# A change to a kernel

A Trainium2 kernel in raw Bass. Each change is traced through the code before it is run; then its result is given, and at the end why.

## The inputs

From the reference program:

~~~python
D_MODEL = 1024
BATCH = 1
SEQ = 256
DEPTH = 2
N_EVEN = (DEPTH + 1) // 2
N_ODD = DEPTH // 2
D_FF = 2816
RMS_EPS = 1e-6
ROPE_THETA = 10000.0
GLA_HEADS = 4
GLA_DK = 64
GLA_DV = 128
GLA_GATE_RANK = 16
GLA_GATE_TAU = 16.0
GLA_CHUNK = 64
POOL_WINDOWS = (2, 4, 8, 16)
POOL_GROUPS = 4
POOL_GROUP_DIM = 128
POOL_DIM = POOL_GROUPS * POOL_GROUP_DIM
ATT_HEADS = 8
ATT_KV_HEADS = 2
ATT_HEAD_DIM = 128
IDX_HEADS = 4
IDX_DIM = 64
TOPK_MAX = 256
Q_BLOCK = 128
EVEN_SIZES = (GLA_HEADS * GLA_DK, GLA_HEADS * GLA_DK, GLA_HEADS * GLA_DV, GLA_HEADS * GLA_DV, GLA_GATE_RANK, POOL_DIM)
EVEN_IN = sum(EVEN_SIZES)
EVEN_SPLITS = tuple(int(s) for s in np.cumsum(EVEN_SIZES)[:-1])
EVEN_MIX = GLA_HEADS * GLA_DV + POOL_DIM
ODD_SIZES = (ATT_HEADS * ATT_HEAD_DIM, ATT_KV_HEADS * ATT_HEAD_DIM, ATT_KV_HEADS * ATT_HEAD_DIM, IDX_HEADS * IDX_DIM, IDX_DIM, IDX_HEADS)
ODD_IN = sum(ODD_SIZES)
ODD_SPLITS = tuple(int(s) for s in np.cumsum(ODD_SIZES)[:-1])
N_MIXERS = 2
def setup_inputs(seed=0):
    out = dict(first_inputs(seed))
    for name, value in second_inputs(seed + 1).items():
        if name != "x":
            out[name + "_2"] = value
    return out
def setup_inputs(seed=0):
    import zlib
    import numpy as np
    out = dict(_drawn_inputs(seed))
    spreads = {}
    factors = {'ffn2_norm': 3.093,
     'gla_out_norm': 3.409,
     'ssm_lam_re_2': 8.0,
     'ssm_b_re_2': 2.773,
     'ssm_b_im_2': 2.67,
     'ssm_c_re_2': 2.762,
     'ssm_b_glu_2': 8.0}
    for name, (base, spread) in spreads.items():
        noise = np.random.default_rng([zlib.crc32(name.encode()), seed]).standard_normal(out[name].shape)
        drawn = base * np.exp(spread * noise) if base else spread * noise
        out[name] = __import__('jax').numpy.asarray(drawn.astype(out[name].dtype))
    for name, factor in factors.items():
        out[name] = (out[name] * factor).astype(out[name].dtype)
    return out
~~~

## The kernel

This version passes the check below. Parts that the changes do not touch are left out, as marked.

~~~python
import math
from contextlib import ExitStack
import concourse.bass as bass
import numpy as np
from concourse import mybir
F32 = mybir.dt.float32
F32R = mybir.dt.float32r
I32 = mybir.dt.int32
ALU = mybir.AluOpType
ACT = mybir.ActivationFunctionType
AX = mybir.AxisListType
P = 128
SEQ = 256
MT = SEQ // P
D = 1024
DK = D // P
D_FF = 2816
FK = D_FF // P
CB = 512
FB = CB // 2
NFB = D_FF // FB
DB = D // CB
# ... lines 23 to 26 left out
GLA_HEADS, GLA_DK, GLA_DV, GLA_CHUNK, GLA_TAU, GATE_RANK = 4, 64, 128, 64, 16.0, 16
GLA_QK = GLA_HEADS * GLA_DK
GLA_V = GLA_HEADS * GLA_DV
# ... lines 30 to 33 left out
ATT_HEADS, KV_HEADS, HD, IDX_HEADS, IDX_DIM = 8, 2, 128, 4, 64
TOPK = min(256, SEQ // 4)
ATT_K, ATT_V, ATT_QI = ATT_HEADS * HD, (ATT_HEADS + KV_HEADS) * HD, (ATT_HEADS + 2 * KV_HEADS) * HD
ATT_WI = ATT_QI + (IDX_HEADS + 1) * IDX_DIM
ODD_IN = ATT_WI + IDX_HEADS
PICKED, BARRED = -3.3e38, -3.0e38
DIFF_HEADS, DIFF_DIM, LAMBDA_INIT = 8, 64, 0.8 - 0.6 * math.exp(-0.3 * 0)
BUCKETS, MAX_DIST = 32, 128
RELN = 384
GROUPS, GCH, STATES = 64, 16, 64
NJ = GROUPS * STATES // P
TC = 128
# ... lines 46 to 49 left out
LINEAR = {
# ... lines 51 to 62 left out
STAGE_KINDS = {
# ... lines 64 to 72 left out
STAGES = ["ffna0", "even", "ffna1", "ffna2", "odd", "ffna3", "final",
          "ffnb0", "diff", "ffnb1", "ple0", "ffnb2", "ssm", "ffnb3", "ple1"]
# ... lines 75 to 81 left out
ROW_GAINS = {"even": ("gla_out_norm", (0,), GLA_V), "final": ("final_norm", (), D),
# ... lines 83 to 97 left out
    units, first, acts, dves, stage = [], {}, [0], [0], {}
    tg = nn = pre = npost = xu = gb = nf = 0
# ... lines 100 to 108 left out
        weights, pairs, in_front, behind = STAGE_KINDS[kind]
        stage[name] = dict(tg=tg, pre=nn if in_front else None, npre=pre, npost=npost, post=nn + 1 if behind else None,
                           xu=xu, gb=gb, nf=nf)
# ... lines 112 to 134 left out
    src, dst = t[:, None] % GLA_CHUNK, t[None, :] % GLA_CHUNK
# ... lines 136 to 162 left out
    steps = np.broadcast_to(np.arange(1, TC + 1, dtype=np.float32)[None], (P, TC))
# ... lines 164 to 175 left out
def build_program(nc, A, out, rel_scratch):
    units, first, acts, dves, stage, N_NORMS, X_ALL = plan()
    ctx = ExitStack()
    with ctx:
# ... lines 180 to 183 left out
        S = Sems()
        def sb(name, shape, dt=F32, where=ctx):
            return where.enter_context(nc.sbuf_tensor(name, shape, dt))
# ... lines 187 to 190 left out
            xT_hi = sb("xT_hi", [P, DK, SEQ], F32R, place)
            xT_lo = sb("xT_lo", [P, DK, SEQ], F32R, place)
# ... lines 193 to 201 left out
        trig = sb("trig", [P, 2, MT, 96])
        neg_lam = sb("neg_lam", [P, 1])
        sm_par = sb("sm_par", [P, 6, NJ])
        acc = ctx.enter_context(nc.psum_tensor("acc", [P, 2 * MT, CB], F32))
        tp = ctx.enter_context(nc.psum_tensor("tp", [P, 2, CB], F32))
        ms = ctx.enter_context(nc.psum_tensor("ms", [P, 2, CB], F32))
# ... lines 208 to 218 left out
                turns = sb("turns", [P, 2, MT, 96], F32, setup)
# ... lines 220 to 233 left out
        with ExitStack() as arena:
# ... lines 235 to 246 left out
            ev_o = sb("ev_o", [P, MT, GLA_V], F32, arena)
# ... lines 248 to 252 left out
            ev_ss = sb("ev_ss", [P, 3, MT * GLA_HEADS], F32, arena)
        with ExitStack() as arena:
            od = sb("od", [P, MT, ODD_IN], F32, arena)
# ... lines 256 to 261 stand in the diff
            od_kiT = sb("od_kiT", [P, SEQ], F32, arena)
            od_rl = sb("od_rl", [P, MT, IDX_HEADS, SEQ], F32, arena)
            od_is = sb("od_is", [P, MT, SEQ], F32, arena)
# ... lines 265 to 268 left out
            od_p = sb("od_p", [P, 2, 2, SEQ], F32, arena)
            od_pT = sb("od_pT", [P, 2, CB], F32, arena)
            od_mx = sb("od_mx", [P, 8, 2, 4], F32, arena)
        with ExitStack() as arena:
            df = sb("df", [P, MT, 3 * D], F32, arena)
            df_qT = sb("df_qT", [P, DIFF_HEADS, SEQ], F32, arena)
            df_kT = sb("df_kT", [P, DIFF_HEADS, SEQ], F32, arena)
            df_flip = sb("df_flip", [P, P], F32, arena)
            df_b = sb("df_b", [P, 2, 2, SEQ], F32, arena)
            df_p = sb("df_p", [P, 2, 2, SEQ], F32, arena)
            df_a = sb("df_a", [P, 2, SEQ], F32, arena)
            df_pT = sb("df_pT", [P, 2, SEQ], F32, arena)
            df_mx = sb("df_mx", [P, 16, 5, 2], F32, arena)
# ... lines 282 to 328 left out
        def pair(tile, k):
            return tile[:, k:k + 2, :].rearrange("p k t -> p (k t)")
        def wait_x(eng, name, cb=DB - 1):
            at = STAGES.index(name) if name else len(STAGES)
# ... lines 333 to 335 left out
            before = STAGES[at - 1]
            if stage[before]["post"] is not None or before == "final":
                eng.wait_ge(S["x_upd"], (stage[name]["xu"] if name else X_ALL) - MT * (DB - 1 - cb))
            else:
# ... lines 340 to 345 stand in the diff
            return (2 * m + hd // 2) * P
# ... lines 347 to 384 left out
        def _(pool):
# ... lines 386 to 437 left out
            def link(ins):
                steps_done[0] += 1
                ins.then_inc(S["pool_step"], 1)
                pool.wait_ge(S["pool_step"], steps_done[0])
# ... lines 442 to 508 left out
            for name in STAGES:
# ... lines 510 to 512 left out
                if name == "even":
# ... lines 514 to 523 left out
                    ]:
                        pool.dma_start(dst, src).then_inc(S["ev_landed"], 16)
                if name == "odd":
                    wait_x(pool, name)
# ... lines 528 to 533 stand in the diff
                    for hd in range(DIFF_HEADS):
                        if hd >= 2:
                            pool.wait_ge(S["df_scores"], MT * (hd - 1))
                        src = bass.AP(rel_scratch.tensor, 2 * hd * RELN, [[1, P], [RELN, 2], [1, SEQ]])
                        pool.dma_start(df_b[:, hd % 2, :, :], src).then_inc(S[f"df_bias{hd % 2}"], 16)
# ... lines 539 to 551 left out
        def _(pe):
            mm = nc.tensor.matmul
            def unit(u, b, lhs_hi, lhs_lo, i=0, per=0, per_b=0, da=0, dd=0):
                _, k, kn, _, cn = units[u]
                if k == 0 and b >= 2:
                    if acts[b - 1]:
                        pe.wait_ge(S["acc_act"], acts[b - 1] + da * i)
                    if dves[b - 1]:
                        pe.wait_ge(S["acc_dve"], dves[b - 1] + dd * i)
# ... lines 561 to 563 left out
                for kk in range(kn):
                    hi, lo = slot(w_hi, u)[:, kk, :], slot(w_lo, u)[:, kk, :]
                    for m in range(MT):
# ... lines 567 to 571 left out
                        ins = mm(o, lhs_lo[:, k + kk, toks], hi, start=False, stop=end)
                ins.then_inc(S["unit_used"], 1)
            def k_at(u):
                n = 0
# ... lines 576 to 590 stand in the diff
                loops = (full - 2) // 2 if full > 2 else 0
                for v in range(2):
                    one(u + v * n, b + v, v == 0)
                if loops:
                    with nc.tensor.Fori(0, loops) as i:
                        for v in range(2):
                            one(u + (2 + v) * n, b + 2 + v, False, i, 2 * n, 2, 2 * a, 2 * d)
                for v in range(2 + 2 * loops, len(blocks)):
                    one(u + v * n, b + v, False)
# ... lines 600 to 609 left out
            def turns_of(tg, src, ready):
                def one(kp):
                    return lambda: turn_pair(tg + kp, 0, 0, lambda j, m: src[:, m, (2 * kp + j) * P:(2 * kp + j + 1) * P],
                                             lambda: ready(kp))
                return [one(kp) for kp in range(src.shape[2] // (2 * P))]
            def turns_of_x(name):
                return turns_of(stage[name]["tg"], x, lambda kp: wait_x(pe, name, kp // 2))
            def turns_before(v, turns):
                for t in turns[0:2] if v == 0 else turns[v + 1:v + 2]:
                    t()
            def setup_rest():
# ... lines 621 to 623 left out
                turn(ms[:, 0, P:GAIN_ROWS], gain_rows[0:GAIN_ROWS - P, 1, :], GAIN_ROWS - P).then_inc(S["gains_turned"], 1)
# ... lines 625 to 630 left out
            def ffn(name):
# ... lines 632 to 635 left out
                turns = turns_of_x(name)
                def turn_h(fb, i=0):
                    count = dves[b0 + fb + 1]
# ... lines 639 to 645 stand in the diff
                    for j in range(2):
                        fb = 1 + j
                        for v in range(n):
                            if v == 2:
                                turn_h(fb - 1, i)
                            unit(u0 + fb * n + v, b0 + fb, xT_hi, xT_lo, i, 2 * n, 2, 2 * MT, 2 * MT)
                u1, b1 = u0 + NFB * n, b0 + NFB
                per_cb = len(k_groups(FK))
                for cb in range(DB):
# ... lines 655 to 660 stand in the diff
                            k_last = units[u1 + v][1] + units[u1 + v][2] - 1
                            pe.wait_ge(S["tp_lo"], tg + 4 + k_last // 2 + 1)
                        unit(u1 + cb * per_cb + v, b1 + cb, hT_hi, hT_lo)
            def emptied(b):
                pe.wait_ge(S["acc_act"], acts[b])
                pe.wait_ge(S["acc_dve"], dves[b])
# ... lines 667 to 673 stand in the diff
                    for t in range(MT):
                        ins = mm(acc[:, g // 2, (g % 2) * SEQ:(g % 2 + 1) * SEQ],
# ... lines 676 to 724 left out
                for m in range(MT):
                    for hd in range(GLA_HEADS):
                        half = slice((hd % 2) * 64, (hd % 2) * 64 + 64)
                        for c in range(2):
                            toks = slice(m * P + c * 64, m * P + c * 64 + 64)
                            at = of_head(m, hd) + c * 64
# ... lines 731 to 737 left out
                for m in range(MT):
                    for hd in range(GLA_HEADS):
                        half = slice((hd % 2) * 64, (hd % 2) * 64 + 64)
# ... lines 741 to 743 left out
                        for c in range(2):
                            if 2 * m + c:
                                ins = mm(o[c * 64:c * 64 + 64, :],
                                         ev_T[half, 2, hd // 2, m * P + c * 64:m * P + c * 64 + 64],
                                         ev_st[half, 2 * m + c - 1, hd // 2, :],
# ... lines 749 to 759 stand in the diff
                    if f >= 4:
                        pe.wait_ge(S["od_T_copied"], f - 3)
                    for j in range(2):
                        for m in range(MT):
                            dst = acc[:, bank, j * SEQ + m * P:j * SEQ + (m + 1) * P]
# ... lines 765 to 775 left out
                pe.wait_ge(S["od_roped"], 1)
# ... lines 777 to 779 left out
                for m in range(MT):
                    n = (m + 1) * P
                    if m:
                        pe.wait_ge(S["od_relu"], 2)
                    for hd in range(IDX_HEADS):
                        half = slice((hd % 2) * 64, (hd % 2) * 64 + 64)
                        ins = mm(ms[:, hd % 2, (hd // 2) * SEQ:(hd // 2) * SEQ + n],
# ... lines 787 to 802 stand in the diff
                    m = s % 2
                    pe.wait_ge(S["od_probs"], s + 1)
# ... lines 805 to 811 left out
                def values(s):
                    hp, m = s // 2, s % 2
# ... lines 814 to 817 left out
                    for j in range(2):
                        for t in range(m + 1):
                            ins = mm(tp[:, g % 2, j * SEQ + m * P:j * SEQ + (m + 1) * P],
                                     od[:, t, ATT_V + (hp // 2) * HD:ATT_V + (hp // 2 + 1) * HD],
                                     od_pT[:, s % 2, (j * (m + 1) + t) * P:(j * (m + 1) + t + 1) * P],
                                     start=(t == 0), stop=(t == m), skip_group_check=True)
# ... lines 824 to 842 stand in the diff
                        pe.wait_ge(S["df_T_copied"], f - 3)
# ... lines 844 to 848 left out
                    ins.then_inc(S["df_turned"], 1)
# ... lines 850 to 867 stand in the diff
                    m = s % 2
                    pe.wait_ge(S["df_probs"], s + 1)
# ... lines 870 to 874 left out
                def values(s):
# ... lines 876 to 879 left out
                    for t in range(m + 1):
                        ins = mm(ms[:, hd % 2, m * P:(m + 1) * P], df_pT[:, s % 2, t * P:(t + 1) * P],
                                 df[:, t, 2 * D + hd * P:2 * D + (hd + 1) * P],
                                 start=(t == 0), stop=(t == m), skip_group_check=True)
                    ins.then_inc(S["df_out"], 1)
# ... lines 885 to 893 stand in the diff
                values(steps - 1)
                linear("w_o", xT_hi, xT_lo, [tg + 4 + v + 1 for v in range(4)],
                       turns_of(tg + 4, df_o, lambda kp: pe.wait_ge(S["df_normed"], 1)))
            def ple(name):
# ... lines 898 to 904 stand in the diff
            def ssm(name):
                st = stage[name]
# ... lines 907 to 971 left out
        def _(act):
            f = nc.scalar.activation
            def split(u, i=0, per=0):
# ... lines 975 to 979 left out
                f(flat(w_hi, u), flat(raw, u), ACT.Copy).then_inc(S["w_rounded"], 1)
            def pair_hi(tg, dst, i=0, per=0, gains=None, base=0):
                act.wait_ge(S["tp_full"], tg + 1 + per * i)
                bank = tp[:, tg % 2, :]
                if gains is None:
                    f(dst, bank, ACT.Copy).then_inc(S["tp_hi"], 1)
                elif gains == "same":
                    f(dst, bank, ACT.Copy, scale=gT[:, base:base + 1]).then_inc(S["tp_hi"], 1)
                else:
                    for j in range(2):
# ... lines 990 to 997 stand in the diff
                            base=gain_row(name) + 2 * kp)
            def norm_in_front(name):
                st = stage[name]
# ... lines 1001 to 1007 left out
            def norm_behind(name, half):
                st = stage[name]
# ... lines 1010 to 1022 stand in the diff
                def evac(blk, b, used):
# ... lines 1024 to 1026 left out
                    f(dst[:, 0, blk * CB:blk * CB + cn], acc[:, 2 * (b % 2), 0:cn], ACT.Copy,
                      scale=rstd[:, nn, 0:1]).then_inc(S["acc_act"], 1)
                return evac
            def squares_behind(nn):
                def evac(blk, b, used):
                    act.wait_ge(S["unit_used"], used)
                    if blk:
                        act.wait_ge(S["acc_act"], acts[b])
                    for m in range(MT):
                        f(ms[:, m, :], acc[:, 2 * (b % 2) + m, :], ACT.Square, scale=D ** -0.5,
                          accum_out=ss[:, nn, m, blk:blk + 1]).then_inc(S["acc_act"], 1)
# ... lines 1038 to 1062 left out
            def ffn(name):
# ... lines 1064 to 1072 left out
                def silus(fb, i=0):
# ... lines 1074 to 1076 left out
                    for m in range(MT):
                        f(silu[:, fb % 2, m, :], acc[:, 2 * ((b0 + fb) % 2) + m, 0:FB], ACT.Silu,
                          scale=rstd[:, nn, m:m + 1]).then_inc(S["acc_act"], 1)
                def turn(fb, i=0, per=0):
# ... lines 1081 to 1083 left out
                    if fb:
                        dst = hT_hi[:, bass.ds(2 * (fb - 1) + 4 * i, 2), :] if per else hT_hi[:, 2 * (fb - 1):2 * fb, :]
# ... lines 1086 to 1096 left out
                n = len(k_groups(FK))
                for cb in range(DB):
# ... lines 1099 to 1104 stand in the diff
                                norm_behind(name, True)
                        split(u1 + cb * n + v + RING)
                        if name == STAGES[0] and cb * n + v < len(setup_steps):
# ... lines 1108 to 1110 left out
            def ssm_trig(g):
# ... lines 1112 to 1116 left out
                f(sm_cos[:, js, :], sm_cos[:, js, :], ACT.Sin, scale=-SAFE_TURN, bias=math.pi / 2).then_inc(S["sm_trig"], 1)
            def even(name):
# ... lines 1119 to 1137 left out
                for e, (bank, sign) in enumerate([(0, 1.0), (0, -1.0), (1, 1.0), (2, 1.0)]):
                    act.wait_ge(S["ev_summed"], bank + 1)
                    f(ev_e[:, e, :, :].rearrange("p m c -> p (m c)"), acc[:, bank, :], ACT.Exp,
                      scale=sign).then_inc(S["ev_exp"], 1)
                act.wait_ge(S["ev_summed"], 4)
                f(ev_dec[:, :, :].rearrange("p a b -> p (a b)"), ms[:, 0, 0:8], ACT.Exp).then_inc(S["ev_exp"], 1)
                for e in range(3):
                    act.wait_ge(S["ev_turned"], e + 1)
                    f(ev_T[:, e, :, :].rearrange("p h t -> p (h t)"), acc[:, e, :], ACT.Copy).then_inc(S["ev_T_copied"], 1)
# ... lines 1147 to 1156 left out
                    ins.then_inc(S["ev_squared"], 1)
                act.wait_ge(S["ev_squared"], MT)
# ... lines 1159 to 1165 stand in the diff
                hi_x(name)
                norm_in_front(name)
                linear("odd_in", front(od, nn))
# ... lines 1169 to 1171 left out
                def copy(k):
                    act.wait_ge(S["od_turned"], k + 1)
                    n = dsts[k].shape[1]
                    f(dsts[k], acc[:, k % 4, 0:n], ACT.Copy).then_inc(S["od_T_copied"], 1)
                copy(0)
                copy(1)
                for m in range(MT):
                    act.wait_ge(S["od_logits"], m + 1)
                    n = (m + 1) * P
                    for hp in range(2):
                        f(od_rl[:, m, :, :].rearrange("p (a b) s -> p a b s", b=2)[:, :, hp, 0:n],
                          ms[:, hp, :].rearrange("p (h s) -> p h s", h=2)[:, :, 0:n], ACT.Relu,
                          scale=IDX_DIM ** -0.5 * IDX_HEADS ** -0.5).then_inc(S["od_relu"], 1)
# ... lines 1185 to 1193 left out
                def copy_probs(s):
                    n = 2 * (s % 2 + 1) * P
                    act.wait_ge(S["od_pT_turned"], s + 1)
                    f(od_pT[:, s % 2, 0:n], acc[:, 2 + s % 2, 0:n], ACT.Copy).then_inc(S["od_pT_copied"], 1)
                for s in range(8):
                    exps(s)
                    if s:
                        copy_probs(s - 1)
                    if s >= 3 and s % 2:
# ... lines 1203 to 1209 stand in the diff
                hi_x(name)
                norm_in_front(name)
                linear("qkv", front(df, nn))
                for k in range(8):
                    act.wait_ge(S["df_turned"], k + 1)
                    f(pair(df_qT if k < 4 else df_kT, 2 * (k % 4)), acc[:, k % 4, :], ACT.Copy).then_inc(S["df_T_copied"], 1)
                def exps(s):
                    m = s % 2
                    n = (m + 1) * P
                    act.wait_ge(S["df_maxed"], s + 1)
# ... lines 1220 to 1226 stand in the diff
                    act.wait_ge(S["df_pT_turned"], s + 1)
                    f(df_pT[:, s % 2, 0:n], tp[:, s % 2, 0:n], ACT.Copy).then_inc(S["df_pT_copied"], 1)
# ... lines 1229 to 1316 left out
        def _(dve):
            tt, ts, stt = nc.vector.tensor_tensor, nc.vector.tensor_scalar, nc.vector.scalar_tensor_tensor
            chain = [0]
            def link(ins):
                chain[0] += 1
                ins.then_inc(S["dve_step"], 1)
                dve.wait_ge(S["dve_step"], chain[0])
            def split(u, i=0, per=0):
# ... lines 1325 to 1327 left out
                tt(flat(w_lo, u), flat(raw, u), flat(w_hi, u).bitcast(F32), ALU.subtract).then_inc(S["w_split"], 1)
            def pair_lo(tg, lo, hi, i=0, per=0, gains=None, base=0):
# ... lines 1330 to 1332 left out
                if gains is None:
                    tt(lo, bank, hi, ALU.subtract).then_inc(S["tp_lo"], 1)
                elif gains == "same":
                    stt(lo, bank, gT[:, base:base + 1], hi, ALU.mult, ALU.subtract).then_inc(S["tp_lo"], 1)
                else:
                    for j in range(2):
# ... lines 1339 to 1346 stand in the diff
                            base=gain_row(name) + 2 * kp)
# ... lines 1348 to 1360 stand in the diff
                def evac(blk, b, used):
                    dve.wait_ge(S["unit_used"], used)
                    dve.wait_ge(S["rstd_ready"], nn + 1)
                    cn = min(CB, dst.shape[2] - blk * CB)
                    ts(dst[:, 1, blk * CB:blk * CB + cn], acc[:, 2 * (b % 2) + 1, 0:cn], rstd[:, nn, 1:2], None,
                       ALU.mult).then_inc(S["acc_dve"], 1)
                return evac
            def add_to_x(scale):
                def evac(blk, b, used):
                    dve.wait_ge(S["unit_used"], used)
                    for m in range(MT):
                        xs = x[:, m, blk * CB:(blk + 1) * CB]
                        stt(xs, acc[:, 2 * (b % 2) + m, :], scale, xs, ALU.mult, ALU.add).then_inc(S["acc_dve"], 1)
                return evac
# ... lines 1375 to 1377 left out
            def gained(name):
                g = stage[name]["gb"]
                def evac(blk, b, used):
# ... lines 1381 to 1467 left out
            def ffn(name):
# ... lines 1469 to 1504 left out
                for cb in range(DB):
# ... lines 1506 to 1511 stand in the diff
                                add_normed(name)
                        split(u1 + cb * n + v + RING)
                        if name == STAGES[0] and cb * n + v < len(setup_steps):
                            setup_steps[cb * n + v]()
            def even(name):
# ... lines 1517 to 1523 left out
                dve.wait_ge(S["acc_act"], acts[b + 5])
                dve.wait_ge(S["acc_dve"], dves[b + 5])
# ... lines 1526 to 1568 left out
                for m in range(MT):
                    for hd in range(GLA_HEADS):
                        c = slice(hd * P, (hd + 1) * P)
                        n = m * GLA_HEADS + hd
                        stt(ev_o[:, m, c], acc[:, 2 + hd % 2, of_head(m, hd):of_head(m, hd) + P], ev_ss[:, 2, n:n + 1], ev_g[:, m, c], ALU.mult,
# ... lines 1574 to 1580 stand in the diff
                cos, sin = bc(at[0]), bc(at[1])
                x1, x2 = src[:, :, 0, :], src[:, :, 1, :]
                tt(t[0], x1, cos, ALU.mult)
                tt(t[1], x2, sin, ALU.mult)
                tt(t[2], x2, cos, ALU.mult)
                link(tt(t[3], x1, sin, ALU.mult))
                tt(dst[:, :, 0, :], t[0], t[1], ALU.subtract)
                return tt(dst[:, :, 1, :], t[2], t[3], ALU.add)
            def odd(name):
# ... lines 1590 to 1595 left out
                dve.wait_ge(S["acc_act"], acts[b + 4])
                dve.wait_ge(S["acc_dve"], dves[b + 4])
                dve.wait_ge(S["trig_ready"], 2)
                for m in range(MT):
                    half = IDX_DIM // 2
# ... lines 1601 to 1617 stand in the diff
                for m in range(MT):
                    n = (m + 1) * P
                    dve.wait_ge(S["od_relu"], 2 * (m + 1))
# ... lines 1621 to 1633 left out
                def score(s):
                    m = s % 2
                    n = (m + 1) * P
                    dve.wait_ge(S["od_scores"], s + 1)
                    if s >= 2:
# ... lines 1639 to 1645 stand in the diff
                def normalize(s):
                    n = (s % 2 + 1) * P
# ... lines 1648 to 1652 left out
                for s in range(8):
                    score(s)
                    if s:
                        normalize(s - 1)
                    if s >= 3 and s % 2:
# ... lines 1658 to 1664 stand in the diff
                lo_x(name)
                root(nn)
                linear("qkv", front(df, nn))
                def score(s):
# ... lines 1669 to 1675 stand in the diff
                    dve.wait_ge(S["df_exp"], 2 * (s + 1))
                    if s >= 2:
# ... lines 1678 to 1681 left out
                    stt(df_a[:, s % 2, 0:n], df_p[:, s % 2, 0, 0:n], df_mx[:, s, 3, 0:1], df_p[:, s % 2, 1, 0:n],
                        ALU.mult, ALU.add).then_inc(S["df_probs"], 1)
                def copy_out(hd):
                    dve.wait_ge(S["df_squared"], hd + 1)
                    nc.vector.tensor_copy(df_o[:, :, hd * P:(hd + 1) * P],
                                          ms[:, hd % 2, 0:SEQ].rearrange("p (m c) -> p m c", m=MT)).then_inc(S["df_o_copied"], 1)
# ... lines 1688 to 1846 left out
~~~

## The check

Each version is built for the chip and then run in the instruction-level simulator with its race detector on. The run must end, and the outputs must be finite and agree with the reference within bounds. A version can fail by a data race, a semaphore race, a deadlock, NaN or inf, wrong values, a read of memory that it has not written, or a refusal by the build. The simulator fills memory that was never written with NaN and refuses most reads of bytes that still belong to an earlier tile. The race detector takes semaphore waits and drains, with what follows from them, as order. Queue order serves between TensorE's matmuls and transposes, except in the row-tile case below; on another engine it does not order a compute instruction's write after an earlier compute instruction's read, whatever the distance. It also counts as data races, when nothing orders them, two engines on one PSUM bank and 32-partition quadrant, reads included; two matmuls from different row tiles of one tiling mode into one bank and quadrant; and two Pool instructions in which different Q7 cores both read or both write the same 16 partitions, the cores being counted from each operand's start partition. A wait on an engine's compute instruction covers its earlier compute instructions. Most reads of SBUF or PSUM bytes last written under another tensor's name are refused, padding included.

## Change 1, to the kernel above

~~~diff
--- before.py
+++ after.py
@@ -256,6 +256,7 @@
             od_r = sb("od_r", [P, MT, ATT_HEADS + KV_HEADS, HD], F32, arena)
             od_ri = sb("od_ri", [P, MT, IDX_HEADS + 2, IDX_DIM], F32, arena)
             od_t = sb("od_t", [P, 4, ATT_HEADS + KV_HEADS, HD // 2], F32, arena)
+            od_ti = sb("od_ti", [P, 4, IDX_HEADS + 1, IDX_DIM // 2], F32, arena)
             od_qT = sb("od_qT", [P, 4, 2, SEQ], F32, arena)
             od_kT = sb("od_kT", [P, KV_HEADS, SEQ], F32, arena)
             od_qiT = sb("od_qiT", [P, 2, SEQ], F32, arena)
@@ -340,6 +341,16 @@
                 last = STAGE_KINDS[before.rstrip("0123456789")][0][-1].format(before)
                 b = first[last][1] + (NFB if before.startswith("ffn") else 0)
                 eng.wait_ge(S["acc_dve"], dves[b + cb + 1])
+        def follower(name):
+            at = STAGES.index(name) + 1
+            if stage[name]["post"] is not None or name == "final" or at == len(STAGES) or STAGES[at] in ("final", "ssm"):
+                return None
+            return STAGES[at]
+        def is_follower(name):
+            at = STAGES.index(name)
+            return at > 0 and follower(STAGES[at - 1]) == name
+        def od_bank(s):
+            return (acc[:, 0, :], acc[:, 1, :], ms[:, 0, :], ms[:, 1, :])[s % 4]
         def state_part(hp, c):
             return ms[:, 1, hp * P:(hp + 1) * P] if c == 1 else acc[:, 3, (2 * hp + c // 2) * P:(2 * hp + c // 2 + 1) * P]
         def of_head(m, hd):
@@ -528,6 +539,25 @@
                     pool.memset(od_fill[:, :], BARRED).then_inc(S["od_cleared"], 1)
                     pool.memset(od_neg[:, :], NEG).then_inc(S["od_cleared"], 1)
                     pool.dma_start(od_bar[:, :, :], A["c_barred"]).then_inc(S["od_landed"], 16)
+                    b = first["odd_in"][1]
+                    pool.wait_ge(S["acc_act"], acts[b + 3])
+                    pool.wait_ge(S["acc_dve"], dves[b + 3])
+                    pool.wait_ge(S["trig_ready"], 2)
+                    tt = nc.gpsimd.tensor_tensor
+                    half, heads = HD // 2, ATT_HEADS + KV_HEADS
+                    for m in range(MT):
+                        src = od[:, m, 0:ATT_V].rearrange("p (h a c) -> p h a c", a=2, c=half)
+                        dst = od_r[:, m, :, :].rearrange("p h (a c) -> p h a c", a=2)
+                        cos, sin = [trig[:, a, m, 0:half].unsqueeze(1).to_broadcast([P, heads, half]) for a in range(2)]
+                        x1, x2 = src[:, :, 0, :], src[:, :, 1, :]
+                        if m:
+                            pool.wait_ge(S["od_qk_roped"], 1)
+                        tt(od_t[:, 0, :, :], x1, cos, ALU.mult)
+                        tt(od_t[:, 1, :, :], x2, sin, ALU.mult)
+                        tt(od_t[:, 2, :, :], x2, cos, ALU.mult)
+                        link(tt(od_t[:, 3, :, :], x1, sin, ALU.mult))
+                        tt(dst[:, :, 0, :], od_t[:, 0, :, :], od_t[:, 1, :, :], ALU.subtract)
+                        tt(dst[:, :, 1, :], od_t[:, 2, :, :], od_t[:, 3, :, :], ALU.add).then_inc(S["od_qk_roped"], 1)
                 if name == "diff":
                     wait_x(pool, name)
                     pool.dma_start(df_flip[:, :], A["c_flip"]).then_inc(S["df_landed"], 16)
@@ -576,15 +606,22 @@
                 while units[u - n][1]:
                     n += 1
                 return n
-            def linear(name, lhs_hi, lhs_lo, tg_need, turns=()):
+            def turns_early(name):
+                if follower(name):
+                    for t in turns_of_x(follower(name))[0:2]:
+                        t()
+            def linear(name, lhs_hi, lhs_lo, tg_need, turns=(), end_of=None, first_turns=True):
                 u, b = first[name]
                 kn, cols, a, d = LINEAR[name]
                 blocks = [v for v in range(u, u + len(units)) if v < len(units) and units[v][0] == name and units[v][1] == 0]
                 n = len(k_groups(kn))
                 def one(u, b, need, i=0, per=0, per_b=0, da=0, dd=0):
                     for v in range(n):
+                        if end_of and u + v + 1 == blocks[-1] + n:
+                            turns_early(end_of)
                         if need:
-                            turns_before(v, turns)
+                            if v or first_turns:
+                                turns_before(v, turns)
                             pe.wait_ge(S["tp_lo"], tg_need[v])
                         unit(u + v, b, lhs_hi, lhs_lo, i, per, per_b, da, dd)
                 full = sum(units[v][4] == CB for v in blocks)
@@ -639,7 +676,8 @@
                     turn_pair(tg + 4 + fb, i, 2, lambda j, m: h[:, fb % 2, m, j * P:(j + 1) * P],
                               lambda: pe.wait_ge(S["acc_dve"], count + 2 * MT * i))
                 for v in range(n):
-                    turns_before(v, turns)
+                    if v or not is_follower(name):
+                        turns_before(v, turns)
                     pe.wait_ge(S["tp_lo"], tg + v + 1)
                     unit(u0 + v, b0, xT_hi, xT_lo)
                 with nc.tensor.Fori(0, (NFB - 1) // 2) as i:
@@ -655,6 +693,8 @@
                     if cb and name == STAGES[0]:
                         setup_rest()
                     for v in range(per_cb):
+                        if cb == DB - 1 and v == per_cb - 1:
+                            turns_early(name)
                         if cb == 0:
                             if v == 1:
                                 turn_h(NFB - 1)
@@ -667,7 +707,8 @@
             def even(name):
                 st = stage[name]
                 tg = st["tg"]
-                linear("even_in", xT_hi, xT_lo, [tg + v + 1 for v in range(4)], turns_of_x(name))
+                linear("even_in", xT_hi, xT_lo, [tg + v + 1 for v in range(4)], turns_of_x(name),
+                       first_turns=not is_follower(name))
                 emptied(first["even_in"][1] + 5)
                 pe.wait_ge(S["ev_landed"], 96)
                 for g in range(4):
@@ -749,11 +790,12 @@
                                          start=False, stop=True, skip_group_check=True)
                 ins.then_inc(S["ev_out"], 1)
                 linear("even_out", xT_hi, xT_lo, [tg + 7] + [tg + 8] * 3,
-                       turns_of(tg + 6, ev_o, lambda kp: pe.wait_ge(S["ev_normed"], MT * GLA_HEADS)))
+                       turns_of(tg + 6, ev_o, lambda kp: pe.wait_ge(S["ev_normed"], MT * GLA_HEADS)), end_of=name)
             def odd(name):
                 st = stage[name]
                 tg = st["tg"]
-                linear("odd_in", xT_hi, xT_lo, [tg + v + 1 for v in range(4)], turns_of_x(name))
+                linear("odd_in", xT_hi, xT_lo, [tg + v + 1 for v in range(4)], turns_of_x(name),
+                       first_turns=not is_follower(name))
                 emptied(first["odd_in"][1] + 4)
                 def turned(f):
                     bank = f % 4
@@ -787,16 +829,16 @@
                                  od_qiT[half, hd // 2, m * P:(m + 1) * P], od_kiT[half, 0:n],
                                  start=True, stop=True, skip_group_check=True)
                     ins.then_inc(S["od_logits"], 1)
-                pe.wait_ge(S["od_roped"], 2)
+                pe.wait_ge(S["od_qk_roped"], MT)
                 for f in range(2, 7):
                     turned(f)
                 def scores(s):
                     hp, m = s // 2, s % 2
                     n = (m + 1) * P
-                    if s >= 2:
-                        pe.wait_ge(S["od_scored"], 2 * (s - 1))
+                    if s >= 4:
+                        pe.wait_ge(S["od_scored"], 2 * (s - 3))
                     for j in range(2):
-                        ins = mm(acc[:, s % 2, j * SEQ:j * SEQ + n], od_qT[:, hp, j, m * P:(m + 1) * P],
+                        ins = mm(od_bank(s)[:, j * SEQ:j * SEQ + n], od_qT[:, hp, j, m * P:(m + 1) * P],
                                  od_kT[:, hp // 2, 0:n], start=True, stop=True, skip_group_check=True)
                     ins.then_inc(S["od_scores"], 1)
                 def turn_probs(s):
@@ -824,19 +866,22 @@
                     ins.then_inc(S["tp_full"] if m else S["od_half"], 1)
                 steps = 2 * ATT_HEADS // 2
                 pe.wait_ge(S["od_T_copied"], 7)
-                scores(0)
+                pe.wait_ge(S["od_relu"], 4)
+                for s in range(3):
+                    scores(s)
                 for s in range(steps):
-                    if s + 1 < steps:
-                        scores(s + 1)
+                    if s + 3 < steps:
+                        scores(s + 3)
                     turn_probs(s)
                     if s:
                         values(s - 1)
                 values(steps - 1)
-                linear("odd_out", xT_hi, xT_lo, [tg + 4 + v + 1 for v in range(4)])
+                linear("odd_out", xT_hi, xT_lo, [tg + 4 + v + 1 for v in range(4)], end_of=name)
             def diff(name):
                 st = stage[name]
                 tg = st["tg"]
-                linear("qkv", xT_hi, xT_lo, [tg + v + 1 for v in range(4)], turns_of_x(name))
+                linear("qkv", xT_hi, xT_lo, [tg + v + 1 for v in range(4)], turns_of_x(name),
+                       first_turns=not is_follower(name))
                 emptied(first["qkv"][1] + 6)
                 for f in range(8):
                     if f >= 4:
@@ -850,18 +895,19 @@
                 def scores(s):
                     hd, m = s // 2, s % 2
                     n = (m + 1) * P
-                    if s >= 2:
-                        pe.wait_ge(S["df_exp"], 2 * (s - 1))
+                    if s >= 4:
+                        pe.wait_ge(S["df_exp"], 2 * (s - 3))
+                    at = (s // 2 % 2) * SEQ
                     for j in range(2):
                         half = slice(j * 64, j * 64 + 64)
-                        mm(acc[:, 2 * (s % 2) + j, 0:n], df_qT[half, hd, m * P:(m + 1) * P],
+                        mm(acc[:, 2 * (s % 2) + j, at:at + n], df_qT[half, hd, m * P:(m + 1) * P],
                            df_kT[half, hd, 0:n], start=True, stop=False, skip_group_check=True)
                     if s == 0:
                         pe.wait_ge(S["df_landed"], 16)
                     if m == 0:
                         pe.wait_ge(S[f"df_bias{hd % 2}"], 16 * (hd // 2 + 1))
                     for j in range(2):
-                        ins = mm(acc[:, 2 * (s % 2) + j, 0:n], df_flip[:, :], df_b[:, hd % 2, j, SEQ - n:SEQ],
+                        ins = mm(acc[:, 2 * (s % 2) + j, at:at + n], df_flip[:, :], df_b[:, hd % 2, j, SEQ - n:SEQ],
                                  start=False, stop=True, skip_group_check=True)
                     ins.then_inc(S["df_scores"], 1)
                 def turn_probs(s):
@@ -885,9 +931,10 @@
                 steps = 2 * DIFF_HEADS
                 pe.wait_ge(S["df_T_copied"], 8)
                 scores(0)
+                scores(1)
                 for s in range(steps):
-                    if s + 1 < steps:
-                        scores(s + 1)
+                    if s + 2 < steps:
+                        scores(s + 2)
                     turn_probs(s)
                     if s:
                         values(s - 1)
@@ -898,7 +945,8 @@
                 st = stage[name]
                 tg = st["tg"]
                 n = name[3]
-                linear("gate" + n, xT_hi, xT_lo, [tg + v + 1 for v in range(4)], turns_of_x(name))
+                linear("gate" + n, xT_hi, xT_lo, [tg + v + 1 for v in range(4)], turns_of_x(name),
+                       first_turns=not is_follower(name))
                 turn_pair(tg + 4, 0, 0, lambda j, m: pl_p[:, m, j * P:(j + 1) * P],
                           lambda: pe.wait_ge(S["pl_landed"], 16 * (int(n) + 1)))
                 linear("ple" + n, pl_hi, pl_lo, [tg + 5])
@@ -990,8 +1038,8 @@
                         ins = f(dst[:, j * SEQ:(j + 1) * SEQ], bank[:, j * SEQ:(j + 1) * SEQ], ACT.Copy,
                                 scale=gT[:, base + j:base + j + 1])
                     ins.then_inc(S["tp_hi"], 1)
-            def hi_x(name):
-                for kp in range(4):
+            def hi_x(name, pairs=None):
+                for kp in pairs or range(2 if is_follower(name) else 0, 4):
                     if name == STAGES[0] and kp:
                         split(kp - 1)
                     pair_hi(stage[name]["tg"] + kp, pair(xT_hi, 2 * kp), gains="each",
@@ -1010,13 +1058,18 @@
                 act.wait_ge(S["var_ready"], st["npost"] + 1)
                 f(std[:, st["post"], :], ss[:, st["post"], :, 0], ACT.Sqrt,
                   scale=4.0 if half else 1.0).then_inc(S["std_ready"], 1)
-            def linear(name, evac):
+            def hi_early(name):
+                if follower(name):
+                    hi_x(follower(name), (0, 1))
+            def linear(name, evac, end_of=None):
                 u, b = first[name]
                 kn, cols, _, _ = LINEAR[name]
                 n = len(k_groups(kn))
                 for blk in range(-(-cols // CB)):
                     for v in range(n):
                         if v == n - 1:
+                            if end_of and (blk + 1) * CB >= cols:
+                                hi_early(end_of)
                             evac(blk, b + blk, u + blk * n + n)
                         split(u + blk * n + v + RING)
             def front(dst, nn):
@@ -1099,6 +1152,8 @@
                     for v in range(n):
                         if cb == 0 and v == 1:
                             pair_hi(tg + 4 + NFB - 1, pair(hT_hi, FK - 2))
+                        if v == n - 1 and cb == DB - 1:
+                            hi_early(name)
                         if v == n - 1 and behind:
                             squares_behind(st["post"])(cb, b1 + cb, u1 + (cb + 1) * n)
                             if cb == DB - 1:
@@ -1159,7 +1214,7 @@
                 f(ev_ss[:, 1, :], ev_ss[:, 0, :], ACT.Sqrt, bias=EPS).then_inc(S["ev_rooted"], 1)
                 for kp in range(2):
                     pair_hi(tg + 6 + kp, pair(xT_hi, 2 * kp))
-                linear("even_out", lambda *a: None)
+                linear("even_out", lambda *a: None, name)
             def odd(name):
                 st = stage[name]
                 tg, nn = st["tg"], st["pre"]
@@ -1203,7 +1258,7 @@
                         pair_hi(tg + 4 + (s - 3) // 2, pair(xT_hi, s - 3))
                 copy_probs(7)
                 pair_hi(tg + 7, pair(xT_hi, 6))
-                linear("odd_out", lambda *a: None)
+                linear("odd_out", lambda *a: None, name)
             def diff(name):
                 st = stage[name]
                 tg, nn = st["tg"], st["pre"]
@@ -1220,7 +1275,8 @@
                     if s >= 2:
                         act.wait_ge(S["df_probs"], s - 1)
                     for j in range(2):
-                        f(df_p[:, s % 2, j, 0:n], acc[:, 2 * (s % 2) + j, 0:n], ACT.Exp, scale=DIFF_DIM ** -0.5,
+                        at = (s // 2 % 2) * SEQ
+                        f(df_p[:, s % 2, j, 0:n], acc[:, 2 * (s % 2) + j, at:at + n], ACT.Exp, scale=DIFF_DIM ** -0.5,
                           bias=df_mx[:, s, 1, j:j + 1], accum_out=df_mx[:, s, 2, j:j + 1]).then_inc(S["df_exp"], 1)
                 def copy_probs(s):
                     n = (s % 2 + 1) * P
@@ -1339,8 +1395,8 @@
                         c = slice(j * SEQ, (j + 1) * SEQ)
                         ins = stt(lo[:, c], bank[:, c], gT[:, base + j:base + j + 1], hi[:, c], ALU.mult, ALU.subtract)
                     ins.then_inc(S["tp_lo"], 1)
-            def lo_x(name):
-                for kp in range(4):
+            def lo_x(name, pairs=None):
+                for kp in pairs or range(2 if is_follower(name) else 0, 4):
                     if name == STAGES[0] and kp:
                         split(kp - 1)
                     pair_lo(stage[name]["tg"] + kp, pair(xT_lo, 2 * kp), pair(xT_hi, 2 * kp), gains="each",
@@ -1348,13 +1404,18 @@
             def root(nn):
                 dve.wait_ge(S["std_ready"], nn + 1)
                 nc.vector.reciprocal(rstd[:, nn, :], std[:, nn, :]).then_inc(S["rstd_ready"], 1)
-            def linear(name, evac):
+            def lo_early(name):
+                if follower(name):
+                    lo_x(follower(name), (0, 1))
+            def linear(name, evac, end_of=None):
                 u, b = first[name]
                 kn, cols, _, _ = LINEAR[name]
                 n = len(k_groups(kn))
                 for blk in range(-(-cols // CB)):
                     for v in range(n):
                         if v == n - 1:
+                            if end_of and (blk + 1) * CB >= cols:
+                                lo_early(end_of)
                             evac(blk, b + blk, u + blk * n + n)
                         split(u + blk * n + v + RING)
             def front(dst, nn):
@@ -1506,6 +1567,8 @@
                     for v in range(n):
                         if cb == 0 and v == 1:
                             pair_lo(tg + 4 + NFB - 1, pair(hT_lo, FK - 2), pair(hT_hi, FK - 2))
+                        if v == n - 1 and cb == DB - 1:
+                            lo_early(name)
                         if v == n - 1:
                             (gained(name) if behind else add_to_x(0.5))(cb, b1 + cb, u1 + (cb + 1) * n)
                             if behind and cb == DB - 1:
@@ -1574,7 +1637,7 @@
                             ALU.mult).then_inc(S["ev_normed"], 1)
                 for kp in range(2):
                     pair_lo(tg + 6 + kp, pair(xT_lo, 2 * kp), pair(xT_hi, 2 * kp))
-                linear("even_out", add_to_x(1.0))
+                linear("even_out", add_to_x(1.0), name)
             def rope(dst, src, heads, half, at, t):
                 def bc(v):
                     return v.unsqueeze(1).to_broadcast([P, heads, half])
@@ -1601,17 +1664,9 @@
                     ins = rope(od_ri[:, m, 0:5, :].rearrange("p h (a c) -> p h a c", a=2),
                                od[:, m, ATT_QI:ATT_WI].rearrange("p (h a c) -> p h a c", a=2, c=half), IDX_HEADS + 1, half,
                                [trig[:, a, m, HD // 2:96] for a in range(2)],
-                               [od_t[:, a, 0:5, 0:half] for a in range(4)])
+                               [od_ti[:, a, :, :] for a in range(4)])
                     link(ins)
                     ins = nc.vector.tensor_copy(od_ri[:, m, 5, :], od_ri[:, m, 4, :])
-                ins.then_inc(S["od_roped"], 1)
-                for m in range(MT):
-                    half = HD // 2
-                    ins = rope(od_r[:, m, :, :].rearrange("p h (a c) -> p h a c", a=2),
-                               od[:, m, 0:ATT_V].rearrange("p (h a c) -> p h a c", a=2, c=half), ATT_HEADS + KV_HEADS, half,
-                               [trig[:, a, m, 0:half] for a in range(2)], [od_t[:, a, :, :] for a in range(4)])
-                    if m == 0:
-                        link(ins)
                 ins.then_inc(S["od_roped"], 1)
                 dve.wait_ge(S["od_landed"], 16)
                 dve.wait_ge(S["od_cleared"], 2)
@@ -1639,7 +1694,7 @@
                         dve.wait_ge(S["od_pT_turned"], s - 1)
                     for j in range(2):
                         nc.vector.tensor_tensor_reduce(
-                            od_p[:, s % 2, j, 0:n], acc[:, s % 2, j * SEQ:j * SEQ + n], od_is[:, m, 0:n],
+                            od_p[:, s % 2, j, 0:n], od_bank(s)[:, j * SEQ:j * SEQ + n], od_is[:, m, 0:n],
                             HD ** -0.5, 2 * NEG, ALU.add, ALU.max, od_mx[:, s, j, 0:1]).then_inc(S["od_scored"], 1)
                     dve.wait_ge(S["od_scored"], 2 * (s + 1))
                     ts(od_mx[:, s, :, 1], od_mx[:, s, :, 0], -1.0, None, ALU.mult).then_inc(S["od_maxed"], 1)
@@ -1658,7 +1713,7 @@
                         pair_lo(tg + 4 + (s - 3) // 2, pair(xT_lo, s - 3), pair(xT_hi, s - 3))
                 normalize(7)
                 pair_lo(tg + 7, pair(xT_lo, 6), pair(xT_hi, 6))
-                linear("odd_out", add_to_x(1.0))
+                linear("odd_out", add_to_x(1.0), name)
             def diff(name):
                 st = stage[name]
                 tg, nn = st["tg"], st["pre"]
@@ -1669,7 +1724,8 @@
                     hd, m = s // 2, s % 2
                     n = (m + 1) * P
                     dve.wait_ge(S["df_scores"], s + 1)
-                    link(nc.vector.tensor_reduce(df_mx[:, s, 0, :], acc[:, 2 * (s % 2):2 * (s % 2) + 2, 0:n], AX.X, ALU.max))
+                    link(nc.vector.tensor_reduce(df_mx[:, s, 0, :], acc[:, 2 * (s % 2):2 * (s % 2) + 2, (s // 2 % 2) * SEQ:(s // 2 % 2) * SEQ + n], AX.X,
+                                                 ALU.max))
                     ts(df_mx[:, s, 1, :], df_mx[:, s, 0, :], -DIFF_DIM ** -0.5, None, ALU.mult).then_inc(S["df_maxed"], 1)
                 def combine(s):
                     n = (s % 2 + 1) * P
~~~

### Trace

1. The diff, in order.
- `od_ti` [128,4,5,32] fp32 is added to the odd arena.
- Helpers `follower`, `is_follower`, `od_bank(s)` (acc 0, acc 1, ms 0, ms 1).
- The q/k rope moves to Pool: reads `od`, `trig`; writes `od_t`, `od_r`; semaphores `pool_step`, `od_qk_roped`.
- PE `linear`, `ffn`, `even`, `odd`, `diff`, `ple`: the follower's turns 0 and 1 go before the last unit of the previous stage (`tp`, `tp_full`).
- PE odd `scores`: four banks, three steps ahead, new wait `od_relu >= 4`.
- PE diff `scores`: column offset `at = (s // 2 % 2) * SEQ`, two steps ahead, wait loosened to `s >= 4`.
- ACT `hi_early` and DVE `lo_early`: pairs 0, 1 of `xT_hi`/`xT_lo` are written before the last evac.
- ACT diff `exps` and DVE diff `score` read at offset `at`.
- The DVE indexer rope uses `od_ti`; the DVE q/k rope is removed; DVE odd `score` reads `od_bank(s)`.

2. Pool rope. All operands are SBUF fp32, legal for GpSimd. `od_ti` adds 4·5·32·4 = 2560 bytes per partition; the total cannot be formed. `ATT_V` = 1280 columns lie in blocks 0 to 2 of 512. The printed pattern `emptied(first["odd_in"][1] + 4)` for 4 blocks (1860 columns) makes `acts[b + 3]` the count after block 2, so both token halves of `od` are written. Is `od_t` overwritten while read? For m=0 `link` orders the four products before the subtract and add; for m=1 `pool.wait_ge(S["od_qk_roped"], 1)` follows the add of m=0 and covers the subtract before it. All operands start at partition 0, so each Q7 core keeps its 16 partitions. DVE now writes only `od_ti`, each slice before `rope` reads it, so `od_t` belongs to Pool alone.

3. Waits that go with the removed DVE block: `if m == 0: link(ins)` and the second `od_roped` increment. PE's `od_roped >= 2` becomes `od_qk_roped >= MT` = 2, reached by Pool's two increments. `od_roped >= 1` is still met by the indexer rope. Reuse of `od_ti` at m=1 sits behind `link(ins)` of m=0. No count is left unreachable.

4. Early turns. `follower` returns None where a post norm updates `x`. Where it returns a stage, `turns_of_x(follower)[0:2]` call `wait_x(pe, name, 0)`, which waits on `acc_dve >= dves[b + 1]`: the evac of column block 0. Turns kp=0,1 read `x` columns 0 to 511 only, and that evac depends on units issued earlier, so no cycle arises. The `tg` numbering keeps its order on PE, ACT and DVE: two pairs early, then `range(2, 4)`.

5. Do early `xT_hi`/`xT_lo` writes hit an operand in use? In `even_out` and `odd_out` the lhs is `xT`. `tg_need` has four entries, so there are four units per block; `turns_before` and `tg + v + 1` pair unit v with k = 2v, 2v+1. The turns come before unit v=3 of the last block, which reads k = 6, 7. The early writes cover k = 0 to 3, last read by units 0 and 1, which precede the transposes on TensorE; `pair_hi` waits on `tp_full` from those transposes, and that wait covers the earlier matmuls. In `ffn` the last units read `hT`. The bodies of `turn_pair` and the loop split at `loops` are partly left out; on the printed lines the writes are ordered.

6. Odd scores. Banks: s=0 acc0, 1 acc1, 2 ms0, 3 ms1, 4 acc0, up to 7 ms1. `od_T_copied >= 7` clears acc, and `od_relu >= 4` clears both `ms` banks of ACT's Relu reads. `scores(4)` waits `od_scored >= 2`, both reads of step 0 in acc0; `scores(7)` waits for 8, the reads of step 3 in ms1. Each step owns a whole bank, and `od_pT` uses acc 2 and 3. `scores(s + 3)` needs DVE `score(s - 1)`, which needs only earlier PE work. Every reuse has its wait.

7. Diff scores, by hand.
- s=0: banks 0, 1, columns 0:128, no `df_exp` wait.
- s=1: banks 2, 3, columns 0:256, no wait.
- s=2: banks 0, 1, `at` = 256, columns 256:384; `if s >= 4` is false, no `df_exp` wait.
- s=3: banks 2, 3, columns 256:512, no `df_exp` wait.
- s=4: banks 0, 1, columns 0:128, waits `df_exp >= 2` (exps of step 0).
- s=15: banks 2, 3, columns 256:512, waits `df_exp >= 24` (exps of step 11).

PE order: `scores(0)`, `scores(1)`, `scores(2)`, then `turn_probs(0)`. `acc` is [P, 4, 512] fp32, so `acc[:, k, :]` is one 2 KiB bank and the two column halves share it, on all 128 partitions.

8. Is `scores(2)` ordered against the readers of step 0? DVE: `dve.wait_ge(S["df_scores"], s + 1)` with s=0, then `tensor_reduce` over `acc[:, 0:2, 0:128]`. ACT: after `df_maxed >= 1`, Exp of `acc[:, j, 0:128]`. Both start once `scores(0)` completes. The first matmuls of `scores(2)` write `acc[:, j, 256:384]` with no wait ahead of them. Its only wait, `df_bias1 >= 16`, comes after those matmuls and is a Pool DMA issued for hd=1 without any dependence on DVE or ACT. In the other direction, the readers wait only for `df_scores >= 1`, which does not cover `scores(2)`. The old `df_exp >= 2 * (s - 1)` for s ≥ 2 was the line that ordered them. The Trainium skill, page "PSUM — Partial Sum Buffer", states that two engines on one bank and quadrant collide even at disjoint columns, and that guarding must go by bank, not address. TensorE writing banks 0 and 1 while VectorE and ScalarE read them is therefore an unordered bank conflict, on every schedule.

9. Later trips repeat it. `scores(4)` waits for exps of step 0 only, while step 2's readers use the same banks; `turn_probs(1)` before it waits `df_probs >= 2`, which covers step 1. In general `scores(s)` is unordered with the readers of step s−2.

10. Values and progress in diff. `start=True` clears written-bits, not data, and each group closes with its `stop=True` bias matmul before the next start in that bank, so the sums stay right. `df_b` for hd=2 waits `df_scores >= 2`, and `scores(4)` needs it after `scores(1)`; no cycle forms. ACT and DVE use the same `at` as PE.

11. Weighing. Steps 2 to 6 close on printed lines, with the space growth small and some bodies left out. Steps 8 and 9 give a conflict that is certain, first at `scores(2)` of the `diff` stage against the DVE max and ACT Exp of step 0 in acc banks 0 and 1. No fault in an earlier stage follows from the printed code. The forecast is a failure by a data race of the PSUM bank kind.

Verdict before the run: it fails with a data race (chance of passing: 4 in 100).

### Result

The version failed with a data race.

~~~text
PsumBankConflict: PSUM bank conflict (core 0): DVE READ(acc) and the earlier PE WRITE(acc) both use PSUM bank 0, partitions 0-31, and nothing orders them: the earlier instruction is PE instruction #5463 and engine DVE is only synchronized with PE instructions through #5456.
Prior Instruction I-5514 :  PE Matmult wait:S[df_bias1]>=16 out=[dt.float32@acc_set+256:[[2048, 128], [1, 128]]] in=[dt.float32@df_b_set+640:[[1024, 128], [1, 128]], dt.float32@df_flip_set:[[128, 128], [1, 128]]] start_tensor_calc=False stop_tensor_calc=True tile_size=(128, 128) tile_position=(0, 0) 
Current Instruction I-12764 : DVE TensorReduce wait:S[df_scores]>=1 out=[dt.float32@df_mx_set:[[160, 128], [1, 2]]] in=[dt.float32@acc_set:[[2048, 128], [512, 2], [1, 128]]] op=AluOpType.max axis=AxisListType.X  update:S[dve_step]++1
~~~

## Trying a fix

Step 8 found this: `acc_set+256` and `df_b_set+640` mark the bias matmul of `scores(2)`, PE #5463, while the DVE `TensorReduce` of step 0, synchronized only through #5456, reads bank 0. Bank sharers must be written before either is read, and reused after both.

~~~diff
--- before.py
+++ after.py
@@ -896,10 +896,10 @@
                     hd, m = s // 2, s % 2
                     n = (m + 1) * P
-                    if s >= 4:
-                        pe.wait_ge(S["df_exp"], 2 * (s - 3))
-                    at = (s // 2 % 2) * SEQ
+                    if hd >= 2:
+                        pe.wait_ge(S["df_exp"], 2 * MT * (hd - 1))
+                    at = m * SEQ
                     for j in range(2):
                         half = slice(j * 64, j * 64 + 64)
-                        mm(acc[:, 2 * (s % 2) + j, at:at + n], df_qT[half, hd, m * P:(m + 1) * P],
+                        mm(acc[:, 2 * (hd % 2) + j, at:at + n], df_qT[half, hd, m * P:(m + 1) * P],
                            df_kT[half, hd, 0:n], start=True, stop=False, skip_group_check=True)
                     if s == 0:
@@ -908,5 +908,5 @@
                         pe.wait_ge(S[f"df_bias{hd % 2}"], 16 * (hd // 2 + 1))
                     for j in range(2):
-                        ins = mm(acc[:, 2 * (s % 2) + j, at:at + n], df_flip[:, :], df_b[:, hd % 2, j, SEQ - n:SEQ],
+                        ins = mm(acc[:, 2 * (hd % 2) + j, at:at + n], df_flip[:, :], df_b[:, hd % 2, j, SEQ - n:SEQ],
                                  start=False, stop=True, skip_group_check=True)
                     ins.then_inc(S["df_scores"], 1)
@@ -1276,6 +1276,6 @@
                         act.wait_ge(S["df_probs"], s - 1)
                     for j in range(2):
-                        at = (s // 2 % 2) * SEQ
-                        f(df_p[:, s % 2, j, 0:n], acc[:, 2 * (s % 2) + j, at:at + n], ACT.Exp, scale=DIFF_DIM ** -0.5,
+                        at = m * SEQ
+                        f(df_p[:, s % 2, j, 0:n], acc[:, 2 * (s // 2 % 2) + j, at:at + n], ACT.Exp, scale=DIFF_DIM ** -0.5,
                           bias=df_mx[:, s, 1, j:j + 1], accum_out=df_mx[:, s, 2, j:j + 1]).then_inc(S["df_exp"], 1)
                 def copy_probs(s):
@@ -1724,6 +1724,6 @@
                     hd, m = s // 2, s % 2
                     n = (m + 1) * P
-                    dve.wait_ge(S["df_scores"], s + 1)
-                    link(nc.vector.tensor_reduce(df_mx[:, s, 0, :], acc[:, 2 * (s % 2):2 * (s % 2) + 2, (s // 2 % 2) * SEQ:(s // 2 % 2) * SEQ + n], AX.X,
+                    dve.wait_ge(S["df_scores"], MT * (hd + 1))
+                    link(nc.vector.tensor_reduce(df_mx[:, s, 0, :], acc[:, 2 * (hd % 2):2 * (hd % 2) + 2, m * SEQ:m * SEQ + n], AX.X,
                                                  ALU.max))
                     ts(df_mx[:, s, 1, :], df_mx[:, s, 0, :], -DIFF_DIM ** -0.5, None, ALU.mult).then_inc(S["df_maxed"], 1)
~~~

Both steps of a head now share two banks. DVE, and ACT behind `df_maxed`, wait for both writes; the head two later waits for all four exps. `scores(s + 2)` stays. Step 2 needs `scores(3)`, issued before `turn_probs(1)`, so no cycle forms, and `df_scores` ends at 16. Each bank keeps one row half, so row tiles stay apart. The risk is a later fault in the early turns or left-out lines. Chance of passing: 82 in 100.

The patched version failed with a data race.

~~~text
PsumBankConflict: PSUM bank conflict (core 0): Activation READ(acc) and the earlier DVE READ(acc) both use PSUM bank 0, partitions 0-31, and nothing orders them: the earlier instruction is DVE instruction #877 and engine Activation is only synchronized with DVE instructions through #876. Two engines may not access one 2048-byte PSUM bank within the same 32-partition quadrant at the same time, reads included and whether or not their bytes overlap (here partitions 0-127 on DVE and 0-127 on Activation): the bank is one single-ported RAM per partition and the hardware does not arbitrate. On trn2 the NEFF runs to completion and NRT reports TRAINIUM_NC_ERROR_TYPE_PSUM_COLLISION (NRT_EXEC_COMPLETED_WITH_ERR, code 1004), a colliding read can return corrupted data and a colliding Activation or DVE write is mostly dropped; measured for every pairing of a PE write, an Activation read or write and a DVE read or write in one block, clean across quadrants and across banks. Order the two with a semaphore wait, or put them on different banks. (neuron-cc's scheduler fences such pairs, in a pass conco
~~~

### A second try, on top of the first

The first race is gone, but the patch fell short: putting both steps of a head into one bank pair made a second conflict. The message stops at "conco". Its Activation read of `acc` bank 0 fits the Exp of step 0, released by `df_maxed >= 1`; the DVE read, #877 against #876, fits the `tensor_reduce` of step 1, which by then runs on the same banks. PE ordered its writes, but nothing ordered the two readers. Making ACT wait for both maxima would rest on left-out lines of the DVE loop. Separate pairs for neighbouring steps, `2 * (s % 2)`, part the readers. The loosened `s >= 4` wait was the original fault: step s must follow both exps of step s-2, so `df_exp` must reach 2 * (s - 1). The alternate columns can stay.

~~~diff
--- before.py
+++ after.py
@@ -896,10 +896,10 @@
                     hd, m = s // 2, s % 2
                     n = (m + 1) * P
-                    if hd >= 2:
-                        pe.wait_ge(S["df_exp"], 2 * MT * (hd - 1))
-                    at = m * SEQ
+                    if s >= 2:
+                        pe.wait_ge(S["df_exp"], 2 * (s - 1))
+                    at = (s // 2 % 2) * SEQ
                     for j in range(2):
                         half = slice(j * 64, j * 64 + 64)
-                        mm(acc[:, 2 * (hd % 2) + j, at:at + n], df_qT[half, hd, m * P:(m + 1) * P],
+                        mm(acc[:, 2 * (s % 2) + j, at:at + n], df_qT[half, hd, m * P:(m + 1) * P],
                            df_kT[half, hd, 0:n], start=True, stop=False, skip_group_check=True)
                     if s == 0:
@@ -908,5 +908,5 @@
                         pe.wait_ge(S[f"df_bias{hd % 2}"], 16 * (hd // 2 + 1))
                     for j in range(2):
-                        ins = mm(acc[:, 2 * (hd % 2) + j, at:at + n], df_flip[:, :], df_b[:, hd % 2, j, SEQ - n:SEQ],
+                        ins = mm(acc[:, 2 * (s % 2) + j, at:at + n], df_flip[:, :], df_b[:, hd % 2, j, SEQ - n:SEQ],
                                  start=False, stop=True, skip_group_check=True)
                     ins.then_inc(S["df_scores"], 1)
@@ -1276,6 +1276,6 @@
                         act.wait_ge(S["df_probs"], s - 1)
                     for j in range(2):
-                        at = m * SEQ
-                        f(df_p[:, s % 2, j, 0:n], acc[:, 2 * (s // 2 % 2) + j, at:at + n], ACT.Exp, scale=DIFF_DIM ** -0.5,
+                        at = (s // 2 % 2) * SEQ
+                        f(df_p[:, s % 2, j, 0:n], acc[:, 2 * (s % 2) + j, at:at + n], ACT.Exp, scale=DIFF_DIM ** -0.5,
                           bias=df_mx[:, s, 1, j:j + 1], accum_out=df_mx[:, s, 2, j:j + 1]).then_inc(S["df_exp"], 1)
                 def copy_probs(s):
@@ -1724,6 +1724,6 @@
                     hd, m = s // 2, s % 2
                     n = (m + 1) * P
-                    dve.wait_ge(S["df_scores"], MT * (hd + 1))
-                    link(nc.vector.tensor_reduce(df_mx[:, s, 0, :], acc[:, 2 * (hd % 2):2 * (hd % 2) + 2, m * SEQ:m * SEQ + n], AX.X,
+                    dve.wait_ge(S["df_scores"], s + 1)
+                    link(nc.vector.tensor_reduce(df_mx[:, s, 0, :], acc[:, 2 * (s % 2):2 * (s % 2) + 2, (s // 2 % 2) * SEQ:(s // 2 % 2) * SEQ + n], AX.X,
                                                  ALU.max))
                     ts(df_mx[:, s, 1, :], df_mx[:, s, 0, :], -DIFF_DIM ** -0.5, None, ALU.mult).then_inc(S["df_maxed"], 1)
~~~

`scores(s + 2)` now waits for `df_exp >= 2 * (s + 1)`, the exps of step s, and these follow the DVE max through `df_maxed`. Neighbouring steps use different banks, so the readers never share one. No cycle can form: the exps of step s need the DVE max of step s, which waits for `df_scores >= s + 1`, and `scores(s)` stands earlier on PE than `scores(s + 2)`. The last wait is 28 of 32 increments. What remains is a fault in a stage after `diff` or in left-out lines. Chance of passing: 88 in 100.

The patched version passed the check.

The pass confirms in the simulator, not on a chip, that this wait cures the conflict. The first try's rule, "Bank sharers must be written before either is read", was neither needed nor enough: a write may also be ordered after the read, and two readers on different engines must be ordered as well. The patch gives up filling step s's banks before its exps are done; `scores(s + 2)` still precedes `turn_probs(s)`, and the offset `at` now separates nothing. The forecast's "so the readers never share one" is too wide: steps s and s+2 share banks, their readers kept apart by `df_exp` and `df_scores`.

## Why change 1 failed

The rule is in the check and in the Trainium skill, "PSUM — Partial Sum Buffer": two engines on one bank and quadrant collide even at disjoint columns, raising an error and corrupting reads. It holds for two readers as well, which the first try met by letting DVE and ACT read neighbouring steps from one bank. Before the change, `df_exp >= 2 * (s - 1)` for s ≥ 2 protected the banks shared by s and s−2. On a chip the fault would show when the accesses overlap in time (not run).

The trace in hindsight. Step 8 decided it, naming `scores(2)` against the DVE max of step 0 in bank 0. Its phrase "without any dependence on DVE or ACT" is too wide: Pool waits for both in the `odd` stage, earlier in its program, but the DMA for hd=1 waits for no reader of step 0. Step 5 wrongly calls the loop split at `loops` partly left out: those lines are printed, and only `turn_pair` is left out. Step 9 describes the same fault on later trips, not a second one; the patched version removes it by waiting for the exps of step s−2. Its general claim goes beyond the printed lines: the `turn_probs` before `scores(s)` waits for `combine(s - 3)`, and whether that follows the DVE max of step s−2 depends on the left-out DVE loop. Step 2 inferred the meaning of `acts[b + 3]` from a pattern, and steps 4 and 5 rested partly on the left-out `turn_pair` and `k_groups`. The patched version keeps the Pool rope, `od_ti`, the early turns and `od_bank`, which settles those doubts for the simulator only.

To carry over. When a pipeline of matmuls into PSUM is deepened and its wait loosened, list the bank of every step in flight, with its readers: a new column offset inside a bank that another engine may still be reading gives no separation, between two readers as little as between a writer and a reader. Any two accesses by different engines to one bank and 32-partition quadrant need an order, and a wait before a bank is refilled must cover the last readers there.
